# A change to a kernel

A Trainium2 kernel in raw Bass. Each change is traced through the code before it is run; then its result is given, and at the end why.

## The inputs

From the reference program:

~~~python
D_MODEL = 1024
BATCH = 1
SEQ = 256
DEPTH = 1
DEC_BATCH = 1
DEC_SEQ = 512
PAST_LEN = 128
POOL_WINDOWS = (2, 4, 8, 16)
N_POOL_GROUPS = 4
POOL_GROUP_DIM = D_MODEL // 8
POOL_DIM = N_POOL_GROUPS * POOL_GROUP_DIM
N_ATT_HEADS = 8
ATT_HEAD_DIM = D_MODEL // (2 * N_ATT_HEADS)
ATT_V_DIM = 2 * ATT_HEAD_DIM
ATT_DIM = N_ATT_HEADS * ATT_V_DIM
QKV_DIM = 3 * ATT_DIM
IN_DIM = POOL_DIM + QKV_DIM
ROPE_THETA = 10000.0
Q_BLOCK = 128
N_BRANCHES = 2
PEER_HEADS = 8
PEER_KEYS = 128
PEER_EXPERTS = PEER_KEYS * PEER_KEYS
PEER_TOPK = 16
PEER_KEY_DIM = 128
PEER_HALF = PEER_KEY_DIM // 2
TOKEN_CHUNK = 128
NORM_EPS = 1e-6
kernel_name = "hybrid_pool_diffattn_peer_encoder"
_drawn_inputs = setup_inputs
def setup_inputs(seed: int = 0) -> dict:
    key = jax.random.key(seed)
    ks = jax.random.split(key, 32)
    f32 = jnp.float32
    nrm = lambda k, shape, s: jax.random.normal(k, shape, dtype=f32) * s
    L, D = DEPTH, D_MODEL
    return {
        "x_prompt": nrm(ks[0], (BATCH, SEQ, D), 1.0),
        "x_sample": nrm(ks[1], (DEC_BATCH, DEC_SEQ, D), 1.0),
        "c_prompt": nrm(ks[2], (BATCH, D), 1.0),
        "c_sample": nrm(ks[3], (DEC_BATCH, D), 1.0),
        "w_ada": nrm(ks[4], (L, D, 6 * D), D ** -0.5),
        "b_ada": nrm(ks[5], (L, 6 * D), 0.02),
        "g_norm1": 1.0 + nrm(ks[6], (L, D), 0.02),
        "w_in": nrm(ks[7], (L, D, IN_DIM), D ** -0.5),
        "pool_w": nrm(ks[8], (L, N_POOL_GROUPS, POOL_GROUP_DIM, POOL_GROUP_DIM), POOL_GROUP_DIM ** -0.5),
        "pool_scale": 1.0 + nrm(ks[9], (L, POOL_DIM), 0.1),
        "w_pool_out": nrm(ks[10], (L, POOL_DIM, D), POOL_DIM ** -0.5),
        "lam_q1": nrm(ks[11], (L, ATT_HEAD_DIM), 0.1),
        "lam_k1": nrm(ks[12], (L, ATT_HEAD_DIM), 0.1),
        "lam_q2": nrm(ks[13], (L, ATT_HEAD_DIM), 0.1),
        "lam_k2": nrm(ks[14], (L, ATT_HEAD_DIM), 0.1),
        "g_sub": 1.0 + nrm(ks[15], (L, ATT_V_DIM), 0.02),
        "w_att_out": nrm(ks[16], (L, ATT_DIM, D), ATT_DIM ** -0.5),
        "w_gate": nrm(ks[17], (L, D, N_BRANCHES * D), D ** -0.5),
        "b_gate": nrm(ks[18], (L, N_BRANCHES * D), 0.02),
        "w_out": nrm(ks[19], (L, D, D), D ** -0.5),
        "g_norm2": 1.0 + nrm(ks[20], (L, D), 0.02),
        "w_peer_q": nrm(ks[21], (L, D, PEER_HEADS * PEER_KEY_DIM), D ** -0.5),
        "peer_keys": nrm(ks[22], (L, PEER_HEADS, 2, PEER_KEYS, PEER_HALF), PEER_HALF ** -0.5),
        "peer_u": nrm(ks[23], (L, PEER_EXPERTS, D), D ** -0.5),
        "peer_v": nrm(ks[24], (L, PEER_EXPERTS, D), PEER_HEADS ** -0.5),
        "g_final": 1.0 + nrm(ks[25], (D,), 0.02),
    }
def setup_inputs(seed=0):
    import zlib
    import numpy as np
    out = dict(_drawn_inputs(seed))
    spreads = {}
    factors = {'g_norm1': 3.728,
     'lam_k1': 3.525,
     'lam_q2': 3.7,
     'lam_k2': 4.762,
     'g_sub': 15.879,
     'b_gate': 7.79,
     'g_norm2': 9.541,
     'g_final': 7.405}
    for name, (base, spread) in spreads.items():
        noise = np.random.default_rng([zlib.crc32(name.encode()), seed]).standard_normal(out[name].shape)
        drawn = base * np.exp(spread * noise) if base else spread * noise
        out[name] = __import__('jax').numpy.asarray(drawn.astype(out[name].dtype))
    for name, factor in factors.items():
        out[name] = (out[name] * factor).astype(out[name].dtype)
    return out
~~~

## The kernel

This version passes the check below. Parts that the changes do not touch are left out, as marked.

~~~python
from contextlib import ExitStack
import numpy as np
import concourse.bass as bass
from concourse import mybir
F32 = mybir.dt.float32
F32R = mybir.dt.float32r
U32 = mybir.dt.uint32
ALU = mybir.AluOpType
ACT = mybir.ActivationFunctionType
AX = mybir.AxisListType
P = 128
D = 1024
KC = D // P
HEADS = 8
# ... lines 15 to 17 left out
SMAX = max(SEQS)
# ... lines 19 to 33 left out
TILE = KC * P
# ... lines 35 to 39 left out
SPLIT_TILES = 4 + 3 * HEADS + 2 * KC
# ... lines 41 to 43 left out
C_ID, C_ONE, C_ROT, C_IOTA, C_EDGE, C_N = 0, 128, 256, 384, 512, 512 + 4 * 16
V_G1, V_G2, V_BADA, V_BGATE, V_PSC, V_GSUB, V_LAM, V_N = 0, 8, 16, 64, 80, 84, 85, 85 + 4 * 64
def after(eng, sem, n):
    if isinstance(n, int) and n <= 0:
        return
    eng.wait_ge(sem, n)
def build(nc, consts, params, rope, keys, pool_w, g_final, x_t, weights, c_rows, table, rows_in, outs):
    with ExitStack() as ctx:
        def sb(name, shape, dt=F32):
            return ctx.enter_context(nc.sbuf_tensor(name, shape, dt))
        def sem(name):
            return ctx.enter_context(nc.semaphore(name))
# ... lines 56 to 61 left out
        score_dram = scratch("score_scratch", blocks * HEADS, P, 2 * P)
# ... lines 63 to 65 left out
        ident, ones, rot = cst[:, C_ID:C_ID + P], cst[:, C_ONE:C_ONE + P], cst[:, C_ROT:C_ROT + P]
# ... lines 67 to 86 left out
        n_hi, n_lo = trunk_sb("n_hi", [P, KC, SMAX], F32R), trunk_sb("n_lo", [P, KC, SMAX], F32R)
        w_hi, w_lo = trunk_sb("w_hi", [P, 3, TILE], F32R), trunk_sb("w_lo", [P, 3, TILE], F32R)
# ... lines 89 to 108 left out
        vh = lay(2, SMAX)
        expd = lay(2, 2, SMAX)
# ... lines 111 to 118 left out
        qk = lay(2, 2, SMAX)
# ... lines 120 to 125 left out
        sigm = expd.rearrange("p x m (a n) -> p (x m a) n", n=2 * P)
        base_topk = 2 * KC * SMAX
        place[0] = base_topk
        keybd = lay(HEADS, 2 * P)
# ... lines 130 to 161 left out
        dot, cf = small[:, 8:12], small[:, 12:16]
        f_ya, f_x1a, f_x1b, f_yb = f_a[:, 0:2, :], f_a[:, 2:4, :], f_a, f_b[:, 0:3, :]
        ps = ctx.enter_context(nc.psum_tensor("ps", [P, 8, 512], F32))
        consts_in = sem("consts_in")
        group_in = sem("group_in")
        phase = sem("phase")
        unit_in = [sem("unit_in0"), sem("unit_in1")]
        c_in, c_sigmoid, ada_in, ada_done = (
            sem("c_in"), sem("c_sigmoid"), [sem("ada_in%d" % i) for i in range(4)], sem("ada_done"))
        lam_dot, lam_exp = sem("lam_dot"), sem("lam_exp")
        sq_ready, sq_summed, var_ready, rstd_ready, norm_done = (
            sem("sq_ready"), sem("sq_summed"), sem("var_ready"), sem("rstd_ready"), sem("norm_done"))
        scaled, n_rounded, n_split = sem("scaled"), sem("n_rounded"), sem("n_split")
        w_hi_ready, w_lo_ready, gate_done = sem("w_hi_ready"), sem("w_lo_ready"), sem("gate_done")
        p_done, p_copied, pool_diff = sem("p_done"), sem("p_copied"), sem("pool_diff")
# ... lines 177 to 182 stand in the diff
            sem("scored"), sem("maxed"), sem("expd_ready"), sem("mixed"), sem("turned"), sem("turned_copied"))
        pv_done, o_copied = sem("pv_done"), sem("o_copied")
        z_done, sig_done, z_ready = sem("z_done"), sem("sig_done"), sem("z_ready")
        out_done, x1_ready, x_again = sem("out_done"), sem("x1_ready"), sem("x_again")
        x1_turned, x1_copied, x1_stored = sem("x1_turned"), sem("x1_copied"), [sem("x1_stored0"), sem("x1_stored1")]
        keys_in, pq_done, pq_copied, keyed, keyed_copied = (
            sem("keys_in"), sem("pq_done"), sem("pq_copied"), sem("keyed"), sem("keyed_copied"))
        scores_stored = [sem("scores_stored0"), sem("scores_stored1")]
        h2_stored = sem("h2_stored")
        o_squared, o_summed, o_var, o_rstd, o_normed = (
            sem("o_squared"), sem("o_summed"), sem("o_var"), sem("o_rstd"), sem("o_normed"))
        diag_ready, gt2_done, gt2_copied, gt2_stored = (
            sem("diag_ready"), sem("gt2_done"), sem("gt2_copied"), sem("gt2_stored"))
        score_loaded, score_free = [sem("score_loaded%d" % i) for i in range(2)], sem("score_free")
        shifted, exped, sel_ready, sel_turned, sel_copied, expert_ready = (
# ... lines 198 to 228 left out
        def load_scores(eng, early, s):
            u = s if early else s + 16
            after(eng, score_free, u)
# ... lines 232 to 236 left out
        qbase = [0, HEADS * SEQS[0] // P]
        tbase = [0, SEQS[0] // P]
        @block.sync
        def _(sp):
# ... lines 241 to 249 left out
            for g, S in enumerate(SEQS):
                if g:
                    all_done(sp)
                if g == 0:
                    sp.dma_start(hbuf[:, :, 0:S], x_t[g]).then_inc(group_in, 16)
                    for x, home in enumerate((ovar, obuf)):
# ... lines 256 to 265 left out
                with sp.Fori(1, HEADS // 2) as i:
# ... lines 267 to 277 left out
                sp.wait_ge(z_done, HEADS * (g + 1))
# ... lines 279 to 293 left out
                for h in range(HEADS):
                    sp.wait_ge(keyed_copied, 8 * g + h + 1)
                    dst = score_dram.rearrange("(t h) p n -> h p t n", h=HEADS)[h, :, tbase[g]:tbase[g] + S // P, :]
                    sp.dma_start(dst, sc[:, h % 2, 0:2 * S].rearrange("p (t n) -> p t n", n=2 * P)
                                 ).then_inc(scores_stored[h % 2], 16)
                    if g and h == HEADS // 2:
# ... lines 300 to 310 left out
            def load_u(n, i, t):
                k = 4 * i + (t + P * n)
                after(sp, u_lo_ready, k - 3)
                sp.dma_start(raw_u[:, t, :], table[bass.ds(4 * i + t, 1), :, 0:D].rearrange("a p n -> (a p) n")
                             ).then_inc(u_in[t], 16)
            def load_v(n, i, t):
                k = 4 * i + (t + P * n)
                after(sp, v_lo_ready, k - 3)
                sp.dma_start(raw_v[:, t, :], table[bass.ds(4 * i + t, 1), :, D:2 * D].rearrange("a p n -> (a p) n")
                             ).then_inc(v_in[t], 16)
            def load_gates(n, i, pair):
                k = 4 * i + (2 * pair + P * n)
                after(sp, coef_ready, k - 2)
# ... lines 324 to 401 left out
            for x, j in enumerate((3, 0, 1, 2)):
# ... lines 403 to 406 left out
        def _(pe):
            mm = nc.tensor.matmul
            pe.wait_ge(consts_in, 32)
            for g, S in enumerate(SEQS):
                B = S // P
# ... lines 412 to 414 left out
                def sum_squares(n0):
                    for c in range(KC):
                        pe.wait_ge(sq_ready, n0 + c + 1)
                        mm(ps[:, 2, 0:S], ones, sq[:, c % 2, 0:S], start=(c == 0),
                           stop=(c == KC - 1)).then_inc(sq_summed, 1)
                def product(bank, w, src, n=KC, normed=False):
                    for k in range(n):
                        if normed:
                            pe.wait_ge(norm_done, KC * g + k + 1)
                        last = mm(ps[:, bank, 0:S], w[:, k, :], src[:, k, 0:S], start=(k == 0), stop=(k == n - 1))
                    return last
                def split_product(bank, tile, k0=0, k1=KC, normed=False):
                    n, j = tile
                    if k0 == 0:
                        pe.wait_ge(w_lo_ready, n + (SPLIT_TILES * g + 1))
                    for k in range(k0, k1):
                        if normed:
                            pe.wait_ge(n_split, KC * g + k + 1)
                        wh, wl = (w[:, j, k * P:(k + 1) * P] for w in (w_hi, w_lo))
                        xh, xl = n_hi[:, k, 0:S], n_lo[:, k, 0:S]
                        for x, (a, c) in enumerate(((wh, xh), (wh, xl), (wl, xh))):
                            last = mm(ps[:, bank, 0:S], a, c, start=k == 0 and x == 0,
                                      stop=k == KC - 1 and x == 2, skip_group_check=True)
                    return last
                def gate_tile(c, m):
                    return 4 + 3 * HEADS + 2 * c + m, 2 if isinstance(c, int) and (c, m) == (1, 0) else m
# ... lines 441 to 443 left out
                for c in range(4):
                    n = 4 * g + c
                    if c >= 2:
                        pe.wait_ge(p_copied, n - 1)
                    split_product(c % 2, (c, 1 + c % 2), normed=c == 0).then_inc(p_done, 1)
                pe.wait_ge(p_copied, 4 * g + 4)
                def mix_groups(c):
                    n = 4 * g + c
                    pe.wait_ge(pool_diff, n + 1)
                    if c:
                        pe.wait_ge(mix_copied, n)
                    mm(ps[:, 7, 0:S], poolw[:, c, :], pdif[:, c, 0:S], start=True, stop=True).then_inc(mix_done, 1)
                def sum_head(m):
                    pe.wait_ge(o_squared, m + 1)
                    after(pe, o_var, m)
                    mm(ps[:, 6, 0:S], ones, sq[:, 0, 0:S], start=True, stop=True).then_inc(o_summed, 1)
# ... lines 460 to 478 stand in the diff
                                                       amix[:, j % 2, kb * P:(kb + 1) * P], ident)
                        last.then_inc(turned, 1)
# ... lines 481 to 500 stand in the diff
                            last.then_inc(gate_done, 1)
                    def rotate(x, i):
                        pe.wait_ge(copied[x], hg + 1)
                        if x == "k":
                            pe.wait_ge(roped["q"], hg + 1)
                        else:
                            after(pe, roped["k"], hg)
# ... lines 508 to 529 stand in the diff
                        gate_part(0, 1, (0, 4))
                        mix_groups(3)
                        gate_part(0, 1, (4, 8))
# ... lines 533 to 542 stand in the diff
                        gate_part(1, 0, (0, 8))
                    if do_att and B > 2:
                        scores(3)
                        turn(2)
                    if do_proj:
                        rotate("k", 1)
                        if B > 2:
                            project("v", 2, 0, part=(1 / B, 3 / B))
                    if do_att and B > 2:
                        turn(3)
                    if do_proj:
                        project("v", 2, 0, part=(1 - 1 / B, 1))
                    if do_att:
                        pe.wait_ge(turned_copied, q0 + B)
                        pe.wait_ge(copied["v"], hg)
# ... lines 558 to 564 stand in the diff
                head(1, 1, True, True)
                with pe.Fori(0, HEADS // 2 - 1) as i:
                    head(2 * i + 2, 0, True, True)
                    head(2 * i + 3, 1, True, True)
                head(HEADS, 0, False, True)
                sum_head(8 * g + HEADS - 1)
                def z_product(j, m):
                    return product(zbanks[j][m], wtile(b + 9 + j, m), (obuf, pdif)[m - 2], 4 if m == 3 else KC)
                unit_landed(pe, b + 9)
                z_product(0, 3)
                split_product(zbanks[1][1], gate_tile(1, 1)).then_inc(gate_done, 1)
                unit_landed(pe, b + 10)
                pe.wait_ge(o_var, 8 * g + 8)
                z_product(1, 3)
                pe.wait_ge(o_normed, 8 * g + 8)
                for j in range(2):
                    z_product(j, 2).then_inc(z_done, 1)
                with pe.Fori(1, KC // 2) as i:
                    for j in range(2):
# ... lines 584 to 586 left out
                        for m in range(2):
                            split_product(zbanks[j][m], gate_tile(c, m)).then_inc(gate_done, 1)
# ... lines 589 to 600 left out
                for t in range(B):
                    after(pe, x1_copied, tbase[g] + t)
                    for k in range(KC):
                        last = nc.tensor.transpose(ps[:, 6 + k // 4, (k % 4) * P:(k % 4 + 1) * P],
                                                   hbuf[:, k, t * P:(t + 1) * P], ident)
                    last.then_inc(x1_turned, 1)
                pe.wait_ge(diag_ready, g + 1)
                pe.wait_ge(x1_copied, tbase[g] + B)
                for k in range(KC):
                    last = mm(ps[:, 6 + k // 4, (k % 4) * P:(k % 4 + 1) * P], ones, diag[:, k, :],
# ... lines 611 to 613 left out
                def key_scores(h):
# ... lines 615 to 618 left out
                    for t in range(B):
                        bank = 2 + 2 * (h % 2) + t // 2
                        o = (t % 2) * 2 * P
                        last = mm(ps[:, bank, o:o + 2 * P], qh[:, h % 2, t * P:(t + 1) * P], keybd[:, h, :],
                                  start=True, stop=True)
                    last.then_inc(keyed, 1)
                for h in range(HEADS):
# ... lines 626 to 631 left out
                    if g and h == 3:
                        pe.wait_ge(gt2_copied, g + 1)
                        for k in range(KC):
                            last = nc.tensor.transpose(ps[:, 6 + k // 4, (k % 4) * P:(k % 4 + 1) * P],
                                                       obuf[:, k, 3 * P:4 * P], ident)
# ... lines 637 to 639 left out
                key_scores(HEADS - 1)
            all_done(pe)
            def products(out, pairs, start, stop):
                for x, (a, b_) in enumerate(pairs):
                    last = mm(out, a, b_, start=start and x == 0, stop=stop and x == len(pairs) - 1,
                              skip_group_check=True)
                return last
            def score(n, k, t):
                pe.wait_ge(u_lo_ready, k + 1)
                after(pe, gelu_done, k - 1)
# ... lines 650 to 665 left out
            def gate_step(s, t, taken):
# ... lines 667 to 669 left out
                after(pe, g_copied, s - 1)
                j = t % 2
                for x in range(4):
                    last = mm(ps[:, 2 + j, x * P:(x + 1) * P], hot1[:, j, x, :], hot2g[:, j, x, :],
                              start=True, stop=True)
                last.then_inc(g_done, 1)
            def turn_block(b, bank):
                for x in range(3):
                    last = nc.tensor.transpose(ps[:, bank, x * P:(x + 1) * P],
                                               sel[:, x, (b % 2) * P:(b % 2 + 1) * P], ident)
# ... lines 680 to 719 left out
        def _(act):
            A = nc.scalar.activation
            act.wait_ge(consts_in, 32)
            act.wait_ge(c_in, 16)
            for x in range(2):
                A(sigm[:, 4 * x:4 * x + 4], c_row[:, 4 * x:4 * x + 4], ACT.Sigmoid).then_inc(c_sigmoid, 1)
            act.wait_ge(lam_dot, 1)
            A(small[:, 2:4], small[:, 0:2], ACT.Exp).then_inc(lam_exp, 1)
            for g, S in enumerate(SEQS):
                B = S // P
# ... lines 730 to 732 left out
                def squares(n0):
                    for c in range(KC):
                        if c >= 2:
                            act.wait_ge(sq_summed, n0 + c - 1)
                        A(sq[:, c % 2, 0:S], hbuf[:, c, 0:S], ACT.Square).then_inc(sq_ready, 1)
# ... lines 738 to 740 left out
                for c in range(2):
                    act.wait_ge(unit_in[b % 2], 16 * (b // 2 + 1))
                    nc.scalar.copy(w_hi[:, 1 + c, :], ring[:, (b % 2) * UNIT + c * TILE:(b % 2) * UNIT + (c + 1) * TILE]
                                   ).then_inc(w_hi_ready, 1)
                act.wait_ge(var_ready, 2 * g + 1)
                A(rstd[:, 0:S], rstd[:, 0:S], ACT.Sqrt).then_inc(rstd_ready, 1)
                def shift(n, dst, c):
                    act.wait_ge(scaled, KC * (2 * g + n) + c + 1)
                    src = dst if n else hbuf
                    A(dst[:, c, 0:S], src[:, c, 0:S], ACT.Identity, bias=mod[:, 24 * n + c, g:g + 1]
                      ).then_inc(norm_done if n else n_rounded, 1)
                def split_weights(j, u, i, later=0):
                    act.wait_ge(unit_in[u % 2], 16 * later + 16 * (u // 2 + 1))
                    o = (u % 2) * UNIT + i * TILE
                    nc.scalar.copy(w_hi[:, j, :], ring[:, o:o + TILE]).then_inc(w_hi_ready, 1)
                for c in range(KC):
                    shift(0, n_hi, c)
                for c in range(4):
                    act.wait_ge(p_done, 4 * g + c + 1)
                    nc.scalar.copy(pbuf[:, c, PAD:PAD + S], ps[:, c % 2, 0:S]).then_inc(p_copied, 1)
                    if c < 2:
                        split_weights(1 + c, b, c + 2)
                    if c:
                        split_weights(c - 1, b + 1, c - 1)
                def root_variance(x):
                    half = ovar[:, x * HEADS // 2:(x + 1) * HEADS // 2, 0:S]
                    act.wait_ge(o_var, 8 * g + (x + 1) * HEADS // 2)
                    A(half, half, ACT.Sqrt).then_inc(o_rstd, 1)
                def load_ada(u, half, home, x):
                    src = weights[bass.ds(u, 1), :, half * UNIT // 2:(half + 1) * UNIT // 2]
                    act.dma_start(home, src.rearrange("a p (k n) -> (a p) k n", k=KC)).then_inc(ada_in[x], 16)
                def load_later(c):
                    act.wait_ge(ada_done, 11 + c if c < 2 else 2 * c + 10)
                    load_ada(ADA_FIRST + 4 + c // 2, c % 2, spare[c % 2], c % 2)
                    load_ada(c // 2, c % 2, shift_home[c % 2], 2 + c % 2)
# ... lines 776 to 787 stand in the diff
                    def turned_out(j):
                        act.wait_ge(turned, q0 + j + 1)
                        if j == 0:
                            after(act, pv_done, hg - 1)
                        nc.scalar.copy(amix_t[:, 0:B, j * P:(j + 1) * P],
                                       ps[:, 5, 0:S].rearrange("p (b n) -> p b n", n=P)).then_inc(turned_copied, 1)
# ... lines 794 to 801 stand in the diff
                    def mix_out(c):
                        act.wait_ge(mix_done, 4 * g + c + 1)
                        A(pdif[:, c, 0:S], ps[:, 7, 0:S], ACT.Copy,
                          scale=par[:, V_PSC + c:V_PSC + c + 1]).then_inc(mix_copied, 1)
                    def split_next(h, par_, i):
                        split_weights(i, b + 1 + par_, i, later=(h - par_) // 2)
                    if do_proj and g == 0:
                        act.wait_ge(ada_done, h + 3)
                        load_ada(ADA_FIRST + (h - par_) // 2, par_, spare[par_], par_)
                    if not do_proj:
                        split_weights(2, b + 10, 0)
                    elif do_att:
# ... lines 814 to 838 stand in the diff
                        for j in range(2, B):
                            turned_out(j)
                            if j + 1 < B:
                                expo(j + 1)
                    if do_proj:
                        raw_out("v", 2, 0)
                    else:
                        root_variance(0)
                    if do_att:
                        act.wait_ge(pv_done, hg)
                        after(act, o_summed, hg - 1)
                        A(sq[:, 0, 0:S], ps[:, 1, 0:S], ACT.Square).then_inc(o_squared, 1)
                        hh = h - 1
                        dst = (obuf[:, hh, 0:S] if isinstance(hh, int)
                               else obuf[:, bass.ds(hh, 1), 0:S].rearrange("p a s -> p (a s)"))
                        nc.scalar.copy(dst, ps[:, 1, 0:S]).then_inc(o_copied, 1)
                head(0, 0, True, False)
                head(1, 1, True, True)
                with act.Fori(0, HEADS // 2 - 1) as i:
                    head(2 * i + 2, 0, True, True)
                    head(2 * i + 3, 1, True, True)
                head(HEADS, 0, False, True)
# ... lines 861 to 869 left out
                for c in range(KC):
# ... lines 871 to 873 left out
                    for m in range(2):
                        last = A(expd[:, c % 2, m, 0:S], ps[:, zbanks[c % 2][m], 0:S], ACT.Sigmoid,
# ... lines 876 to 883 left out
                def x1_out(t):
# ... lines 885 to 887 left out
                    nc.scalar.copy(x1tok[:, t % 2, :].rearrange("p (a n) -> p a n", a=2),
                                   ps[:, 6:8, :]).then_inc(x1_copied, 1)
                act.wait_ge(var_ready, 2 * g + 2)
                A(rstd[:, 0:S], rstd[:, 0:S], ACT.Sqrt).then_inc(rstd_ready, 1)
                for c in range(KC):
                    if c % 2 == 0 and c // 2 < B:
# ... lines 894 to 896 left out
                nc.scalar.copy(gt2row.rearrange("p (a n) -> p a n", a=2), ps[:, 6:8, :]).then_inc(gt2_copied, 1)
                for h in range(HEADS + 1):
                    if h < HEADS:
# ... lines 900 to 902 left out
                        nc.scalar.copy(qh[:, h % 2, 0:S], ps[:, h % 2, 0:S]).then_inc(pq_copied, 1)
                    if g and h == HEADS // 2:
                        act.wait_ge(xg_turned, 1)
                        nc.scalar.copy(xg_row.rearrange("p (a n) -> p a n", a=2), ps[:, 6:8, :]).then_inc(xg_copied, 1)
                    if h:
# ... lines 908 to 911 left out
                        bank = 2 + 2 * (m % 2)
                        nc.scalar.copy(sc[:, m % 2, 0:2 * S].rearrange("p (a n) -> p a n", n=512),
                                       ps[:, bank:bank + S // 256, :]).then_inc(keyed_copied, 1)
            all_done(act)
            copy = nc.scalar.copy
            def split_u(k, i, n, t):
                act.wait_ge(u_in[t % 4], 16 * i + (16 * (P // 4) * n + 16 * (t // 4 + 1)))
                after(act, s_done, k - 1)
                copy(whole(u_hi[:, t % 2]), raw_u[:, t % 4, :]).then_inc(u_hi_ready, 1)
            def split_v(k, i, n, t):
                act.wait_ge(v_in[(t + 4) % 4], 16 * i + (16 * (P // 4) * n + 16 * ((t + 4) // 4)))
                after(act, v_done, k - 1)
                copy(v_hi[:, t % 2, :], raw_v[:, (t + 4) % 4, :]).then_inc(v_hi_ready, 1)
            def gelu(n, k, t):
                act.wait_ge(s_done, k + 1)
                after(act, c_lo_ready, k - 1)
                A(coef[:, t % 2, 0:WIDTH[n]], ps[:, t % 2, 0:WIDTH[n]], ACT.Gelu).then_inc(gelu_done, 1)
            def split_coef(n, k, t):
                act.wait_ge(coef_ready, k + 1)
                after(act, v_done, k - 1)
                copy(c_hi[:, t % 2, 0:WIDTH[n]], coef[:, t % 2, 0:WIDTH[n]]).then_inc(c_hi_ready, 1)
            def split_h(n):
                act.wait_ge(h_in[n], 16 * (n + 1))
                h = (h_a, h_b)[n]
                copy(whole(h[:, 0]), whole(h_raw[n])).then_inc(h_hi_ready, 1)
            def scale_hot(s, col, t):
                act.wait_ge(hot2_ready, s + 1)
                after(act, g_done, s - 1)
                for x in range(4):
                    last = A(hot2g[:, t % 2, x, :], hot2[:, t % 2, x, :], ACT.Copy, scale=sel_t[:, 2, bass.ds(col + x, 1)])
                last.then_inc(hot2g_ready, 1)
            def copy_gates(s, half, col, t):
                act.wait_ge(g_done, s + 1)
                copy(staged[:, half, :, bass.ds(col, 4)],
# ... lines 946 to 960 left out
            def exp_block(b0, nb, n):
                act.wait_ge(shifted, n)
                v = sel[:, 2, b0 * P:(b0 + nb) * P]
                A(v, v, ACT.Exp).then_inc(exped, 1)
            def take_block(b, bank, done):
                last = copy(sel_t[:, :, (b % 2) * P:(b % 2 + 1) * P], ps[:, bank, 0:3 * P].rearrange("p (x n) -> p x n", x=3))
                if done:
                    last.then_inc(sel_copied, 1)
            def gathered(j, t):
                act.wait_ge(dotted, j + 1)
                after(act, row_used, j - 3)
                A(dot[:, t:t + 1], dot[:, t:t + 1], ACT.Gelu)
                act.drain()
                A(cf[:, t:t + 1], dot[:, t:t + 1], ACT.Copy, scale=gate_g[:, bass.ds(j, 1)]).then_inc(cf_ready, 1)
# ... lines 975 to 997 left out
            def norm_y(part, sums, var):
                if part == 1:
                    act.wait_ge(y_ready, 1)
                    for j in range(2):
                        last = A(f_x1a[:, j, :], f_ya[:, j, :], ACT.Square, accum_out=sums[:, j:j + 1])
                    last.then_inc(y_squared, 1)
                else:
                    act.wait_ge(y_var, 1)
                    A(var, var, ACT.Sqrt).then_inc(y_rstd, 1)
# ... lines 1007 to 1070 left out
            for x, j in enumerate((3, 0, 1, 2)):
                act.wait_ge(y_ready, 2 + x)
                last = A(f_x1b[:, j, :], f_yb[:, j, :] if j < 3 else g_acc, ACT.Square, accum_out=small[:, j:j + 1])
            last.then_inc(y_squared, 1)
            act.wait_ge(y_var, 2)
            A(small[:, 4:8], small[:, 4:8], ACT.Sqrt).then_inc(y_rstd, 1)
        @block.vector
        def _(dve):
            V = nc.vector
            tt, ts, stt = V.tensor_tensor, V.tensor_scalar, V.scalar_tensor_tensor
# ... lines 1081 to 1084 left out
            def top16(src, spare_, val, idx):
                V.max(val[:, 0:8], src)
                dve.drain()
                V.max_index(idx[:, 0:8], val[:, 0:8], src)
                last = V.match_replace(spare_, val[:, 0:8], src, NEG)
                dve.drain()
                V.max(val[:, 8:16], spare_)
                dve.drain()
                V.max_index(idx[:, 8:16], val[:, 8:16], spare_)
                return last
            def search(early, s, col, part):
                if part == 0:
                    dve.wait_ge(score_loaded[0 if early else 1], 16 * s + 16)
                    V.tensor_copy(jf[:, 0, 0:1], score_in[:, 0, 0:1])
                    dve.drain()
                if part < 2:
                    top16(score_in[:, part, :], cand[:, part].rearrange("p a b -> p (a b)")[:, 0:P], best[:, part, :], besti[:, part, :])
                    if part == 1:
                        dve.drain()
                        V.tensor_copy(bestf[:], besti[:]).then_inc(score_free, 1)
                    dve.drain()
                elif part == 2:
# ... lines 1107 to 1114 left out
                    V.tensor_copy(jf[:], jhalf[:])
                    dve.drain()
                else:
                    V.tensor_copy(sel[:, 2, bass.ds(col, TOPK)], pair[:])
# ... lines 1119 to 1124 left out
                    V.tensor_reduce(sel[:, 0:2, bass.ds(col, TOPK)], cand[:], AX.X, ALU.add)
# ... lines 1126 to 1130 left out
            V.tensor_reduce(small[:, 0:2], rtmp[:, 0:128].rearrange("p (m n) -> p m n", m=2), AX.X,
# ... lines 1132 to 1136 left out
            def row_sum(out, tile, g, dump):
                V.tensor_tensor_reduce(out=dump, in0=tile, in1=c_row[:, 4 * g:4 * g + 4, :], scale=1.0, scalar=0.0,
# ... lines 1139 to 1182 left out
            for x, home in enumerate((ovar, obuf)):
# ... lines 1184 to 1190 left out
            for g, S in enumerate(SEQS):
                B = S // P
# ... lines 1193 to 1195 left out
                def inverse(dst, src, n):
                    ts(dst, src, 1.0 / n, EPS, ALU.mult, ALU.add)
                    dve.drain()
                    return V.reciprocal(dst, dst)
                def norm(n, dst):
# ... lines 1201 to 1204 left out
                        stt(out=dst[:, c, 0:S], in0=hbuf[:, c, 0:S], scalar=scl[:, g, n, c:c + 1],
                            in1=rstd[:, 0:S], op0=ALU.mult, op1=ALU.mult).then_inc(scaled, 1)
                    if n == 0:
                        dve.drain()
                        for c in range(KC):
                            dve.wait_ge(n_rounded, KC * g + c + 1)
                            stt(out=n_lo[:, c, 0:S], in0=hbuf[:, c, 0:S], scalar=mod[:, c, g:g + 1],
                                in1=n_hi[:, c, 0:S].bitcast(F32), op0=ALU.add, op1=ALU.subtract).then_inc(n_split, 1)
                norm(0, hbuf)
                if g == 0:
                    silu(1)
                def head_variance(m):
                    dve.wait_ge(o_summed, m + (8 * g + 1))
                    v = ovar[:, bass.ds(m, 1), 0:S].rearrange("p a s -> p (a s)")
                    inverse(v, ps[:, 6, 0:S], P).then_inc(o_var, 1)
# ... lines 1220 to 1230 stand in the diff
                        pe_ = j % 2
                        zs = small[:, 8 + 2 * pe_:10 + 2 * pe_]
                        dve.wait_ge(expd_ready, q0 + j + 1)
                        after(dve, turned, q0 + j - 1)
                        V.reciprocal(zs, zs)
                        dve.drain()
                        ts(expd[:, pe_, 1, 0:S], expd[:, pe_, 1, 0:S], zs[:, 1:2], nlam[:, 0:1], ALU.mult, ALU.mult)
                        dve.drain()
                        stt(out=amix[:, pe_, 0:S], in0=expd[:, pe_, 0, 0:S], scalar=zs[:, 0:1],
                            in1=expd[:, pe_, 1, 0:S], op0=ALU.mult, op1=ALU.add).then_inc(mixed, 1)
                    def rope_(x, i):
                        dst = qk[:, par_, i, 0:S]
                        dve.wait_ge(copied[x], hg + 1)
                        after(dve, scored, q0)
                        tt(dst, qkraw[:, i, 0:S], cossin[:, 0, 0:S], ALU.mult)
                        dve.wait_ge(rotated[x], hg + 1)
                        tt(rtmp[:, 0:S], ps[:, 2, 0:S], cossin[:, 1, 0:S], ALU.mult)
                        dve.drain()
                        tt(dst, dst, rtmp[:, 0:S], ALU.add).then_inc(roped[x], 1)
                    def later_unit(i):
                        if g == 0 and do_proj:
# ... lines 1252 to 1266 stand in the diff
                    if do_proj:
                        rope_("k", 1)
                    later_unit(1)
                    if do_att:
                        if B > 2:
                            mix(3)
                        if not isinstance(h, int) or h >= 2:
                            head_variance(h - 2)
                head(0, 0, True, False)
                head(1, 1, True, True)
                with dve.Fori(0, HEADS // 2 - 1) as i:
                    head(2 * i + 2, 0, True, True)
                    head(2 * i + 3, 1, True, True)
                head(HEADS, 0, False, True)
                for h in range(HEADS):
                    if h == HEADS // 2:
                        head_variance(HEADS - 1)
                    if h % (HEADS // 2) == 0:
                        dve.wait_ge(o_rstd, 2 * g + h // (HEADS // 2) + 1)
                    stt(out=obuf[:, h, 0:S], in0=obuf[:, h, 0:S], scalar=gsub[:, 0:1], in1=ovar[:, h, 0:S],
                        op0=ALU.mult, op1=ALU.mult).then_inc(o_normed, 1)
                def branches(c, j):
                    z = zbuf[:, bass.ds(c, 1), 0:S].rearrange("p a s -> p (a s)")
                    att = expd[:, j, 1, 0:S]
                    dve.wait_ge(sig_done, c + (8 * g + 1))
                    tt(z, ps[:, zbanks[j][3], 0:S], expd[:, j, 0, 0:S], ALU.mult)
# ... lines 1293 to 1300 left out
                with dve.Fori(0, KC // 2 - 1) as i:
                    for j in range(2):
# ... lines 1303 to 1305 left out
                        if g:
                            for x in range(1 + j):
                                for part in range(4):
                                    search(True, 3 * i + (j + x), 48 * i + 16 * (j + x), part)
# ... lines 1310 to 1312 left out
                if g:
                    for part in range(4):
                        search(True, Z_SEARCHES - 1, 16 * (Z_SEARCHES - 1), part)
# ... lines 1316 to 1327 left out
                for k in range(KC):
                    last = ts(diag[:, k, :], ident, mod[:, 40 + k, g:g + 1], None, ALU.mult)
# ... lines 1330 to 1332 left out
                if g:
                    with dve.Fori(Z_SEARCHES, 16) as i:
                        for part in range(4):
                            search(True, i, 16 * i, part)
# ... lines 1337 to 1340 left out
            def hot_keys(s, col, t, taken):
                j = t % 2
                dve.wait_ge(sel_copied, taken)
                after(dve, hot2g_ready, s - 1)
                tt(hot2[:, j], each(sel_t[:, 1, :], col), iota.unsqueeze(1).broadcast_to(four),
                   ALU.is_equal).then_inc(hot2_ready, 1)
                after(dve, g_done, s - 1)
# ... lines 1348 to 1375 left out
            def shift_block(b0, nb):
                h = nb * HEADS
                v = sel[:, 2, b0 * P:(b0 + nb) * P].rearrange("p (h k) -> p h k", k=TOPK)
                V.tensor_copy(gsum[:, 0:h], v[:, :, 0])
                dve.drain()
                tt(v, v, gsum[:, 0:h].unsqueeze(2).broadcast_to((P, h, TOPK)), ALU.subtract).then_inc(shifted, 1)
            def norm_block(b0, nb, n):
                h = nb * HEADS
                v = sel[:, 2, b0 * P:(b0 + nb) * P].rearrange("p (h k) -> p h k", k=TOPK)
                dve.wait_ge(exped, n)
                V.tensor_reduce(gsum[:, 0:h], v, AX.X, ALU.add)
                dve.drain()
                V.reciprocal(gsum[:, 0:h], gsum[:, 0:h])
# ... lines 1389 to 1393 left out
            def row_dot(i, t):
                dve.wait_ge(row_in[t], 16 * i + 16)
                V.tensor_tensor_reduce(out=rows[:, t, 0:D], in0=rows[:, t, 0:D], in1=x_tok, scale=1.0, scalar=0.0,
# ... lines 1397 to 1415 left out
            def norm_y(part):
                sums, var = small[:, 0:2], small[:, 4:6]
                if part == 0:
# ... lines 1419 to 1424 left out
                elif part == 1:
                    dve.drain()
                    tt(f_ya, f_ya, f_x1a, ALU.add).then_inc(y_ready, 1)
                elif part == 2:
# ... lines 1429 to 1436 left out
            def body(n, i, stage=0, building=False, search_col=None, first=False, last=False, prep=None):
                for t in range(4):
# ... lines 1439 to 1462 left out
                    elif first:
                        for part in (0, 1) if t % 2 == 0 else (2, 3):
                            search(False, t // 2, 16 * (t // 2), part)
# ... lines 1466 to 1517 left out
        def _(pool):
            G = nc.gpsimd
            for g, S in enumerate(SEQS):
# ... lines 1521 to 1525 left out
                def lower(n, j, u, i):
                    pool.wait_ge(w_hi_ready, n + (SPLIT_TILES * g + 1))
                    o = (u % 2) * UNIT + i * TILE
                    G.tensor_tensor(w_lo[:, j, :], ring[:, o:o + TILE], w_hi[:, j, :].bitcast(F32), ALU.subtract
                                    ).then_inc(w_lo_ready, 1)
# ... lines 1531 to 1549 left out
                def head_weights(h, par_):
                    for i in range(3):
                        lower(3 * h + (4 + i), i, b + 1 + par_, i)
# ... lines 1553 to 1558 left out
                with pool.Fori(2, HEADS // 2) as i:
# ... lines 1560 to 1563 left out
                for c in range(KC):
                    for m in range(2):
                        lower(4 + 3 * HEADS + 2 * c + m, 2 if (c, m) == (1, 0) else m, b + 9 + c, m)
# ... lines 1567 to 1579 left out
            for j in range(P):
                after(pool, row_used, j - 3)
# ... lines 1582 to 1584 left out
def shape_constants():
# ... lines 1586 to 1594 left out
    for n, w in enumerate(WINDOWS):
# ... lines 1596 to 1603 left out
def kernel(**inputs):
# ... lines 1605 to 1619 left out
    for h in range(HEADS):
# ... lines 1621 to 1636 left out
    keys = np.zeros((P, HEADS, 2 * P), f)
# ... lines 1638 to 1654 left out
    outs = [nc.dram_tensor("out_%d" % g, (1, S, D), F32, kind="ExternalOutput").ap() for g, S in enumerate(SEQS)]
# ... lines 1656 to 1659 left out
~~~

## The check

Each version is built for the chip and then run in the instruction-level simulator with its race detector on. The run must end, and the outputs must be finite and agree with the reference within bounds. A version can fail by a data race, a semaphore race, a deadlock, NaN or inf, wrong values, a read of memory that it has not written, or a refusal by the build. The simulator fills memory that was never written with NaN and refuses most reads of bytes that still belong to an earlier tile.

## Change 1, to the kernel above

~~~diff
--- before.py
+++ after.py
@@ -177,6 +177,7 @@
         mix_done, mix_copied = sem("mix_done"), sem("mix_copied")
         proj = {k: sem(k + "_proj") for k in "qkv"}
         copied = {k: sem(k + "_copied") for k in "qkv"}
+        vt_copied, v_turned = sem("vt_copied"), sem("v_turned")
         rotated = {k: sem(k + "_rotated") for k in "qk"}
         roped = {k: sem(k + "_roped") for k in "qk"}
         scored, maxed, expd_ready, mixed, turned, turned_copied = (
@@ -460,19 +461,26 @@
                 def head(h, par_, do_proj, do_att):
                     hg = 8 * g + h
                     q0 = qbase[g] + (h - 1) * B
+                    two = int(B == 2)
+                    def score_bank(j, m):
+                        return ps[:, 3 + m + 3 * two * j, 0:S]
                     def scores(j):
                         if j == 0:
                             for x in "qk":
                                 after(pe, roped[x], hg)
-                        after(pe, expd_ready, q0 + j)
+                        after(pe, expd_ready, q0 + j - two)
+                        if two and j and (not isinstance(h, int) or h >= 3):
+                            pe.wait_ge(o_var, hg - 2)
                         o = 1 - par_
                         for m in range(2):
                             r = slice(HALF * m, HALF * m + HALF)
-                            last = mm(ps[:, 3 + m, 0:S], qk[r, o, 0, j * P:(j + 1) * P], qk[r, o, 1, 0:S],
+                            last = mm(score_bank(j, m), qk[r, o, 0, j * P:(j + 1) * P], qk[r, o, 1, 0:S],
                                       start=True, stop=True)
                         last.then_inc(scored, 1)
                     def turn(j):
                         pe.wait_ge(mixed, q0 + j + 1)
+                        if two and j == 0:
+                            pe.wait_ge(copied["v"], hg)
                         after(pe, turned_copied, q0 + j)
                         for kb in range(B):
                             last = nc.tensor.transpose(ps[:, 5, kb * P:(kb + 1) * P],
@@ -481,20 +489,18 @@
                     def project(x, i, bank, free_sem=None, free_n=0, part=(0, 1)):
                         after(pe, free_sem, free_n)
                         n, j = 3 * h + (4 + i), i
-                        if x != "v":
-                            last = split_product(bank, (n, j), int(part[0] * KC), int(part[1] * KC))
-                        else:
-                            if part[0] == 0:
-                                pe.wait_ge(w_lo_ready, n + (SPLIT_TILES * g + 1))
-                            for t in range(int(part[0] * B), int(part[1] * B)):
-                                for k in range(KC):
-                                    wh, wl = (w[:, j, k * P:(k + 1) * P] for w in (w_hi, w_lo))
-                                    xh, xl = (y[:, k, t * P:(t + 1) * P] for y in (n_hi, n_lo))
-                                    for y, (a, c) in enumerate(((xh, wh), (xh, wl), (xl, wh))):
-                                        last = mm(ps[:, bank, t * P:(t + 1) * P], a, c, start=k == 0 and y == 0,
-                                                  stop=k == KC - 1 and y == 2, skip_group_check=True)
+                        last = split_product(bank, (n, j), int(part[0] * KC), int(part[1] * KC))
                         if part[1] == 1:
                             last.then_inc(proj[x], 1)
+                    def turn_v():
+                        pe.wait_ge(vt_copied, hg)
+                        if two:
+                            after(pe, turned_copied, q0)
+                        else:
+                            after(pe, copied["v"], hg - 1)
+                        for t in range(B):
+                            last = nc.tensor.transpose(ps[:, 7 - 2 * two, t * P:(t + 1) * P], vh[:, 0, t * P:(t + 1) * P], ident)
+                        last.then_inc(v_turned, 1)
                     def gate_part(j, m, part):
                         last = split_product(zbanks[j][m], gate_tile(j, m), *part)
                         if part[1] == KC:
@@ -508,22 +514,35 @@
                         mm(ps[:, 2, 0:S], rot, qkraw[:, i, 0:S], start=True, stop=True).then_inc(rotated[x], 1)
                     if do_att:
                         scores(0)
+                        if two:
+                            scores(1)
                     if do_proj:
-                        project("q", 0, 0, copied["v"], hg, part=(0, 0.75))
+                        project("q", 0, 0, vt_copied, hg, part=(0, 1 - 0.25 * (1 - two)))
+                        if do_att:
+                            turn_v()
                     else:
+                        turn_v()
+                        gate_part(0, 0, (0, 4))
+                        pe.wait_ge(copied["v"], 8 * g + HEADS)
                         mix_groups(0)
-                        pe.wait_ge(copied["v"], 8 * g + HEADS)
-                        gate_part(0, 0, (0, 4))
                         mix_groups(1)
                         gate_part(0, 0, (4, 8))
                     if do_att:
+                        if not two:
+                            if not isinstance(h, int) or h >= 2:
+                                sum_head(hg - 2)
+                            scores(1)
+                            turn(0)
+                    if do_proj:
+                        if not two:
+                            project("q", 0, 0, part=(0.75, 1))
+                        project("k", 1, 1, o_copied, hg - 1, part=(0, 0.5))
+                    if do_att and two:
+                        pe.wait_ge(expd_ready, q0 + 2)
                         if not isinstance(h, int) or h >= 2:
                             sum_head(hg - 2)
-                        scores(1)
-                        turn(0)
                     if do_proj:
-                        project("q", 0, 0, part=(0.75, 1))
-                        project("k", 1, 1, o_copied, hg - 1, part=(0, 0.5))
+                        pass
                     else:
                         mix_groups(2)
                         pe.wait_ge(roped["k"], 8 * g + HEADS)
@@ -533,10 +552,13 @@
                     if do_att:
                         if B > 2:
                             scores(2)
-                        turn(1)
+                        turn(1 - two)
                     if do_proj:
                         rotate("q", 0)
                         project("k", 1, 1, part=(0.5, 1))
+                    if do_att and two:
+                        turn(1)
+                    if do_proj:
                         project("v", 2, 0, copied["q"], hg + 1, part=(0, 1 / B))
                     else:
                         pe.wait_ge(mix_copied, 4 * g + 4)
@@ -558,7 +580,7 @@
                         if do_proj:
                             pe.wait_ge(copied["k"], hg + 1)
                         for kb in range(B):
-                            last = mm(ps[:, 1, 0:S], vh[:, 1 - par_, kb * P:(kb + 1) * P],
+                            last = mm(ps[:, 1, 0:S], vh[:, 1, kb * P:(kb + 1) * P],
                                       amix_t[:, kb, 0:S], start=(kb == 0), stop=(kb == B - 1))
                         last.then_inc(pv_done, 1)
                 head(0, 0, True, False)
@@ -776,12 +798,15 @@
                 def head(h, par_, do_proj, do_att):
                     hg = 8 * g + h
                     q0 = qbase[g] + (h - 1) * B
+                    two = int(B == 2)
+                    def score_bank(j, m):
+                        return ps[:, 3 + m + 3 * two * j, 0:S]
                     def expo(j):
                         pe_ = j % 2
                         act.wait_ge(maxed, q0 + j + 1)
                         after(act, mixed, q0 + j - 1)
                         for m in range(2):
-                            last = A(expd[:, pe_, m, 0:S], ps[:, 3 + m, 0:S], ACT.Exp,
+                            last = A(expd[:, pe_, m, 0:S], score_bank(j, m), ACT.Exp,
                                      bias=small[:, 4 + 2 * pe_ + m:5 + 2 * pe_ + m], scale=HALF ** -0.5,
                                      accum_out=small[:, 8 + 2 * pe_ + m:9 + 2 * pe_ + m])
                         last.then_inc(expd_ready, 1)
@@ -794,8 +819,8 @@
                     def raw_out(x, i, bank):
                         act.wait_ge(proj[x], hg + 1)
                         if x == "v":
-                            after(act, pv_done, hg - 1)
-                            nc.scalar.copy(vh[:, par_, 0:S], ps[:, bank, 0:S]).then_inc(copied[x], 1)
+                            after(act, v_turned, hg)
+                            nc.scalar.copy(vh[:, 0, 0:S], ps[:, bank, 0:S]).then_inc(vt_copied, 1)
                         else:
                             after(act, roped[x], hg)
                             nc.scalar.copy(qkraw[:, i, 0:S], ps[:, bank, 0:S]).then_inc(copied[x], 1)
@@ -814,25 +839,39 @@
                         split_next(h, par_, 2)
                     if do_att:
                         expo(0)
+                        if two:
+                            expo(1)
+                            if do_proj:
+                                raw_out("q", 0, 0)
+                        act.wait_ge(v_turned, hg)
+                        after(act, pv_done, hg - 1)
+                        nc.scalar.copy(vh[:, 1, 0:S], ps[:, 7 - 2 * two, 0:S]).then_inc(copied["v"], 1)
                         if not do_proj:
                             mix_out(0)
                             mix_out(1)
-                        turned_out(0)
-                        expo(1)
+                        if not two:
+                            turned_out(0)
+                            expo(1)
                     if do_proj:
-                        raw_out("q", 0, 0)
+                        if not (two and do_att):
+                            raw_out("q", 0, 0)
                         split_next(h + 1, 1 - par_, 0)
+                        if two and do_att:
+                            turned_out(0)
                     else:
+                        if two:
+                            turned_out(0)
                         mix_out(2)
                         mix_out(3)
-                    if do_att:
+                    if do_att and not two:
                         turned_out(1)
-                        if B > 2:
-                            expo(2)
+                        expo(2)
                     if do_proj:
                         raw_out("k", 1, 1)
                         split_next(h + 1, 1 - par_, 1)
-                    else:
+                    if do_att and two:
+                        turned_out(1)
+                    if not do_proj:
                         act.wait_ge(gate_done, 2 * KC * g + 2)
                         split_weights(1, b + 10, 1)
                     if do_att:
@@ -1220,11 +1259,14 @@
                 def head(h, par_, do_proj, do_att):
                     hg = 8 * g + h
                     q0 = qbase[g] + (h - 1) * B
+                    two = int(B == 2)
+                    def score_bank(j, m):
+                        return ps[:, 3 + m + 3 * two * j, 0:S]
                     def maxima(j):
                         pe_ = j % 2
                         nm = small[:, 4 + 2 * pe_:6 + 2 * pe_]
                         dve.wait_ge(scored, q0 + j + 1)
-                        V.tensor_reduce(nm, ps[:, 3:5, 0:S], AX.X, ALU.max)
+                        V.tensor_reduce(nm, ps[:, 3 + 3 * two * j:5 + 3 * two * j, 0:S], AX.X, ALU.max)
                         dve.drain()
                         ts(nm, nm, -HALF ** -0.5, None, ALU.mult).then_inc(maxed, 1)
                     def mix(j):
@@ -1252,15 +1294,18 @@
                             both_groups(2 * h + 4 * ADA_FIRST, par_, spare[par_], 8 * h + (32 - 8 * par_), i)
                     if do_att:
                         maxima(0)
+                        if two:
+                            maxima(1)
                         mix(0)
-                        maxima(1)
+                        if not two:
+                            maxima(1)
                         mix(1)
-                    later_unit(0)
                     if do_att:
                         if B > 2:
                             maxima(2)
                     if do_proj:
                         rope_("q", 0)
+                    later_unit(0)
                     if do_att and B > 2:
                         mix(2)
                         maxima(3)
~~~

### Trace

1. The hunks in order.
 - Semaphores: adds `vt_copied` and `v_turned`.
 - PE `head`, first part: `two`, and `score_bank` (banks 3,4, plus banks 6,7 for j=1 when B=2). New wait counts in `scores` and `turn`.
 - PE `project`/`turn_v`: V is projected transposed into bank 0, then turned from `vh[:, 0]` into bank 7 (B=4) or bank 5 (B=2).
 - PE order: for B=2, both scores come first; `turn(0)` and `sum_head` move later. In the last head, `gate_part(0,0)` and `mix_groups` are reordered.
 - PE `turn(1 - two)`, then `turn(1)` for B=2. PV reads `vh[:, 1]`.
 - ACT: `expo` uses `score_bank`, `raw_out("v")` writes `vh[:, 0]`, a new copy fills `vh[:, 1]`, and `turned_out`/`mix_out`/`raw_out` are reordered.
 - DVE: `maxima(1)` comes before `mix(0)` for B=2; `later_unit(0)` moves after `rope_("q", 0)`.

2. V arithmetic. `split_product(bank, tile)` uses the weight as stationary operand and writes [v-dim, tokens] to bank 0. The parts for B=2 are k 0..4 and 4..8 (the middle part is guarded by `B > 2`). For B=4 they are 0..2, 2..6 and 6..8. `start` is at k=0 only and `stop` at k=7, so every k is covered once. `turn_v` transposes each 128 block, giving tokens on partitions, as PV needs. For the q part at B=2, `1 - 0.25 * (1 - two)` is 1.0, so `part[1] == 1` still increments `proj`. Layout closes.

3. `vh` slots. Does ACT overwrite `vh[:, 0]` before the transposes read it? `after(act, v_turned, hg)` at head h waits for the turns of heads up to h (head 1 makes the first). That closes it. `vh[:, 1]` is rewritten after `after(act, pv_done, hg - 1)`, the previous head's PV; PV waits on `copied["v"], hg`. Both slots are written before they are read.

4. Score banks at B=2. With q0 = 2(h-1) in group-local counts, j=0 waits `expd_ready` q0-1, the previous head's j=0 exponential. For j=1 it waits q0, the previous j=1. Bank 6 also holds `sum_head`: head h-1 ran `sum_head(hg-3)`, whose reader raises `o_var` to hg-2, and `pe.wait_ge(o_var, hg - 2)` waits for it from h=3. Within the head, `sum_head(hg-2)` follows `pe.wait_ge(expd_ready, q0 + 2)`. Banks 6 and 3/4 are ordered.

5. Bank 5 at B=2. `turn_v` waits `turned_copied` q0, so earlier turns have been copied. `turn(0)` waits `copied["v"], hg`, so the V copy out of bank 5 has ended. `turn(1)` waits `turned_copied` q0+1. At B=4, `turn_v` uses bank 7 behind `copied["v"], hg-1`, and `mix_groups(0)` follows `copied["v"], 8g+8`. Ordered.

6. Progress of a middle head at B=2, h=3, q0=4.
 - PE: scores 4 and 5, q, `turn_v`, half of k, `sum_head`, `turn(0)`, `rotate("q", 0)`, rest of k, `turn(1)`, v.
 - ACT: `expo(0)`, `expo(1)`, q copy, V copy, `turned_out(0)`, k copy, `turned_out(1)`, v copy.
 - DVE: maxima 0 and 1, mix 0 and 1, rope q.

 `turned_out(0)` needs `turn(0)`, which needs `mixed` 5 and the V copy, both already passed. The k copy needs `proj["k"]`, which comes after `turn(0)` and after `rotate("q", 0)`, whose q copy is done. `turn(1)` waits for `turned_copied` 5, already issued. No cycle here.

7. Last head at B=2: `head(HEADS, 0, False, True)`, group-local q0 = 14 and mix counts from 0. If the 256-token group is g=0, the absolute values are these. PE in order:
 - scores(0), scores(1), `turn_v`, half a gate tile;
 - `pe.wait_ge(copied["v"], 8 * g + HEADS)`;
 - `mix_groups(0)`, `mix_groups(1)` (waits `mix_copied` 1), the gate's second half;
 - `pe.wait_ge(expd_ready, q0 + 2)`, `sum_head(6)`;
 - `mix_groups(2)` (waits `mix_copied` 2), the `roped["k"]` wait, `gate_part(0, 1, (0, 4))`, `mix_groups(3)`, `gate_part(0, 1, (4, 8))`;
 - only then `turn(1 - two)`, which is `turn(0)`, and later `turn(1)`.

8. ACT in the same head: `split_weights(2, b + 10, 0)`, `expo(0)`, `expo(1)`, V copy, `mix_out(0)`, `mix_out(1)`. Then, in the branch without projection, it runs
 `if two: turned_out(0)`
 and after that `mix_out(2)` and `mix_out(3)`.

9. Can `mix_groups(3)` get through? It executes `pe.wait_ge(mix_copied, n)` with n = 3. Increments come only from `mix_out`, one each: `mix_out(0)` and `mix_out(1)` bring it to 2. The third is from `mix_out(2)`, behind `turned_out(0)` on ACT. `turned_out(0)` begins with `act.wait_ge(turned, q0 + j + 1)`, that is 15. Heads 1 to 7 gave 14 turns, so the fifteenth is this head's `turn(0)`. On PE that stands after `mix_groups(3)`. PE therefore waits on ACT and ACT waits on PE.

10. Could a reorder free it? The Trainium skill states that ScalarE's queue is strict FIFO and that TensorE's matmuls run in program order, with only weight loads pulled ahead. A semaphore wait on either stream blocks the later instructions. Neither engine has another source for these counts: `mix_copied` is incremented in `mix_out`, `turned` in `turn`. The hunks are contiguous around the three printed lines `gate_part(0, 1, (0, 4))`, `mix_groups(3)`, `gate_part(0, 1, (4, 8))`, so nothing unseen stands between them. In the old order `turn(0)` preceded `mix_groups(2)`, which is why the old ACT order worked.

11. B=4 for comparison: `turn(0)` is in the `if not two` block ahead of `mix_groups(2)`, and ACT runs `turned_out(0)`, `expo(1)`, then `mix_out(2)`. No cycle there. It is the two-block group that stops.

12. DVE: at B=2 `maxima(1)` writes `small[:, 6:8]` after `scored`, which itself waited for the last exponential that read them. `mix(1)` waits `expd_ready` q0+2. Moving `later_unit(0)` behind `rope_` only delays it; the full body of `both_groups`, which it calls, is left out.

13. Weighing: bank and buffer reuse close in the printed lines for the earlier heads. The cycle of steps 7 to 9 is certain on every schedule and is met in the last head of the 256-token group: PE at `mix_groups(3)`, ACT at `turned_out(0)`. The forecast is a deadlock.

Verdict before the run: it deadlocks (chance of passing: 3 in 100).

### Result

The version deadlocked.

~~~text
DeadlockException: Deadlock detected!
simulate(): machine quiescent with 50 timeline(s) still parked — deadlock:
  core 0 I-12222: parked on SemWait { wait: SyncWait { sync_type: semaphore, id: 122, ant_name: Some("w_hi_ready"), wait_mode: sem_ge_imm, wait_value: Some(32), wait_reg: None }, receive_overhead_ns: 35 }
  core 0 I-12997: parked on SemWait { wait: SyncWait { sync_type: semaphore, id: 150, ant_name: Some("z_done"), wait_mode: sem_ge_reg, wait_value: None, wait_reg: Some("SP_tmp_106") }, receive_overhead_ns: 0 }
[cut]
~~~

## Trying a fix

Step 9 found it. The printed `w_hi_ready` wait for 32 is Pool's `lower` of tile 31, fed by `split_weights(1, b + 10, 1)`, behind the stuck `turned_out(0)`; `z_done` is downstream. The rest is cut. `mix_out(2)` and `mix_out(3)` must precede `turned_out(0)`, matching PE's order.

~~~diff
--- before.py
+++ after.py
@@ -860,8 +860,8 @@
                             turned_out(0)
                     else:
+                        mix_out(2)
+                        mix_out(3)
                         if two:
                             turned_out(0)
-                        mix_out(2)
-                        mix_out(3)
                     if do_att and not two:
                         turned_out(1)
~~~

`mix_out(2)` now raises `mix_copied` to 3 before ACT waits for a turn, so `mix_groups(3)` passes and PE reaches `turn(0)`. `turned_out(0)` then releases `turn(1)`, and `turned_out(1)` still precedes the `gate_done` wait. No count or buffer changes, and group 1 keeps its order. The remaining risk is a race or wrong value later in the kernel, hidden so far by the early stop, especially where left-out lines use banks 6 and 7 or the moved `later_unit(0)`. Chance of passing: 80 in 100.

The patched version passed the check.

The run confirms that the order of ACT's copies in the last two-block head was the fault and the check found no second failure behind it; the patched version was not run on a chip. The patch cures: no wait is added or dropped. It gives up only the early place of `turned_out(0)` in that head. The try said that both calls must come first, but with PE's order as it stands only `mix_out(2)` must: PE waits for the fourth `mix_copied` only after `turn(0)` and `turn(1)`, so `mix_out(3)` could have stayed behind `turned_out(0)`. PE could be mended instead, by issuing `turn(0)` ahead of `mix_groups(2)` there; that was not run.

## Why change 1 failed

Two in-order streams stop for good when each holds, behind its own unmet wait, the increment that the other's wait needs. The code sets both orders, and the Trainium skill's PSUM page gives ScalarE's strict FIFO and the program order of matmuls. Before the change PE issued `turn(0)` ahead of `mix_groups(2)`, so `turned_out(0)` could run before the last two `mix_out` calls. A chip would hang too, as the waits are in the program.

The trace in hindsight. Steps 7 to 9 decided it and hold. Step 7's "If the 256-token group is g=0" is borne out by the wait value 32, which fits only g = 0. Step 4 closed "Banks 6 and 3/4" and left out bank 7, where `expo(1)` reads and `mix_groups(0)` writes in the last head. There `copied["v"]`, raised by ACT after `expo(1)`, stands between them, and the patched version passed with that wait alone.

To carry over. When a change reorders stages on an engine, follow each shape and each special iteration, such as the last, on every engine involved and check that each in-order wait has its increment issued ahead of any wait that depends back on it.
